# A change to a kernel

A Trainium2 kernel in Tile. Each change is traced through the code before it is run; then its result is given, and at the end why.

## The inputs

From the reference program:

~~~python
D_MODEL = 1024
BATCH = 1
SEQ = 1024
DEPTH = 2
N_META = 16
BLOCK_Q = 128
N_A_LAYERS = DEPTH // 2
N_B_LAYERS = DEPTH - N_A_LAYERS
SB_HEADS = 16
SB_HEAD_DIM = D_MODEL // SB_HEADS
DIFF_HEADS = 8
DIFF_QK_DIM = D_MODEL // DIFF_HEADS // 2
DIFF_V_DIM = 2 * DIFF_QK_DIM
ROPE_DIM = DIFF_QK_DIM // 4
ROPE_THETA = 500000.0
D_FF = 4 * D_MODEL
EPS = 1e-6
kernel_name = "yoco_stickbreak_diffattn_hybrid"
_drawn_inputs = setup_inputs
def setup_inputs(seed: int = 0) -> dict:
    key = jax.random.key(seed)
    ks = jax.random.split(key, 20)
    nrm = jax.random.normal
    f32 = jnp.float32
    def w(k, shape, fan_in):
        return nrm(k, shape, f32) * fan_in ** -0.5
    def gain(k, shape):
        return 1.0 + 0.05 * nrm(k, shape, f32)
    return {
        "x": nrm(ks[0], (BATCH, SEQ, D_MODEL), f32),
        "meta_tokens": nrm(ks[1], (N_META, D_MODEL), f32),
        "a_norm_g": gain(ks[2], (N_A_LAYERS, D_MODEL)),
        "a_w_qkv": w(ks[3], (N_A_LAYERS, D_MODEL, 3 * D_MODEL), D_MODEL),
        "a_w_o": w(ks[4], (N_A_LAYERS, D_MODEL, D_MODEL), D_MODEL),
        "kv_norm_g": gain(ks[5], (D_MODEL,)),
        "kv_w": w(ks[6], (D_MODEL, DIFF_HEADS * (2 * DIFF_QK_DIM + DIFF_V_DIM)), D_MODEL),
        "kv_k_norm_g": gain(ks[7], (2, DIFF_QK_DIM)),
        "b_norm_g": gain(ks[8], (N_B_LAYERS, D_MODEL)),
        "b_w_q": w(ks[9], (N_B_LAYERS, D_MODEL, DIFF_HEADS * 2 * DIFF_QK_DIM), D_MODEL),
        "b_q_norm_g": gain(ks[10], (N_B_LAYERS, 2, DIFF_QK_DIM)),
        "b_lambda": 0.1 * nrm(ks[11], (N_B_LAYERS, 4, DIFF_QK_DIM), f32),
        "b_subln_g": gain(ks[12], (N_B_LAYERS, DIFF_V_DIM)),
        "b_w_o": w(ks[13], (N_B_LAYERS, DIFF_HEADS * DIFF_V_DIM, D_MODEL), DIFF_HEADS * DIFF_V_DIM),
        "mlp_norm_g": gain(ks[14], (DEPTH, D_MODEL)),
        "mlp_w_in": w(ks[15], (DEPTH, D_MODEL, D_FF), D_MODEL),
        "mlp_w_out": w(ks[16], (DEPTH, D_FF, D_MODEL), D_FF),
    }
def setup_inputs(seed=0):
    import zlib
    import numpy as np
    out = dict(_drawn_inputs(seed))
    spreads = {}
    factors = {'kv_k_norm_g': 5.485, 'b_norm_g': 6.253, 'b_q_norm_g': 4.932, 'b_subln_g': 3.261}
    for name, (base, spread) in spreads.items():
        noise = np.random.default_rng([zlib.crc32(name.encode()), seed]).standard_normal(out[name].shape)
        drawn = base * np.exp(spread * noise) if base else spread * noise
        out[name] = __import__('jax').numpy.asarray(drawn.astype(out[name].dtype))
    for name, factor in factors.items():
        out[name] = (out[name] * factor).astype(out[name].dtype)
    return out
~~~

## The kernel

This version passes the check below. Parts that the changes do not touch are left out, as marked.

~~~python
import math
from contextlib import ExitStack
import concourse.bass as bass
import concourse.tile as tile
from concourse import mybir
from concourse._compat import with_exitstack
F32 = mybir.dt.float32
F32R = mybir.dt.float32r
BF16 = mybir.dt.bfloat16
AF = mybir.ActivationFunctionType
ALU = mybir.AluOpType
AX = mybir.AxisListType
PSUM = bass.MemoryType.PSUM
DRAM = bass.MemoryType.DRAM
P = 128
NM = 16
SEQ = 1024
T = NM + SEQ
D = 1024
KT = D // P
FF = 4 * D
# ... lines 22 to 25 left out
EPS = 1e-6
# ... lines 27 to 29 left out
NMF = 3
# ... lines 31 to 69 left out
def kernel_body(ctx: ExitStack, tc: tile.TileContext, inp, out):
# ... lines 71 to 73 left out
    def pool(name, bufs=1, stack=ctx, **kw):
# ... lines 75 to 105 left out
    def evac(o, i, ps=True, scale=None):
# ... lines 107 to 110 left out
        elif scale is None:
# ... lines 112 to 115 left out
    def scopy(o, i):
# ... lines 117 to 122 left out
        elif e == "v":
# ... lines 124 to 132 left out
    def mm(o, l, r, start, stop, **kw):
        return nc.tensor.matmul(o, lhsT=l, rhs=r, start=start, stop=stop, **kw)
    def tr(o, i, ident):
        return nc.tensor.transpose(out=o, in_=i, identity=ident)
    def pin(ins):
        tc.keep_in_program_order(ins)
    const = pool("const")
    dr = pool("dr", space=DRAM)
    cst = const.tile([P, C_D1], F32, name="cst")
    nc.sync.dma_start(out=cst, in_=inp["cst"][:, :C_D1])
    idf = cst[:, C_ID:C_ID + P]
    idr = const.tile([P, P], F32R, name="idr")
    nc.vector.tensor_copy(out=idr, in_=idf)
    idb = const.tile([P, 3, P], BF16, name="idb")
    nc.vector.tensor_copy(out=idb[:, 0, :], in_=idf)
    ones = const.tile([P, P], F32, name="ones")
    nc.gpsimd.memset(ones, 1.0)
    epst = const.tile([P, 1], F32, name="epst")
    nc.gpsimd.memset(epst, EPS)
    gains = const.tile([P, 48], F32, name="gains")
# ... lines 153 to 157 left out
    y_d = dr.tile([SEQ, D], F32, name="y_d")
    gqk = const.tile([P, 4, HD], F32, name="gqk")
# ... lines 160 to 162 left out
    nlam = const.tile([P, 1], F32, name="nlam")
    rsx = const.tile([P, 9], F32, name="rsx")
    BL = ((1, 2, 3, 0), (4, 5, 6), (7, 8))
# ... lines 166 to 168 left out
    def rstd_from(acc, n, pp, tp, r, tag):
        ps = pp.tile([P, 512], F32, tag="mm", name=f"rs_{tag}")
        mm(ps[:, :n], ones, acc, True, True)
        act(r, ps[:, :n], AF.Sqrt, scale=1.0 / D, bias=epst)
# ... lines 173 to 187 left out
    def mm3(ps, wh, wl, xh, xl, first, last):
        mm(ps, wh, xh, first, False)
        mm(ps, wh, xl, False, False)
        mm(ps, wl, xh, False, last)
# ... lines 192 to 206 left out
    def spans(lo, n):
        return [(c, max(lo, c0) - c0, min(lo + n, c0 + m) - max(lo, c0)) for c, (c0, m) in enumerate(CH)
# ... lines 209 to 217 left out
    def scores(pp, qa, qb, kk, n, msk, tag, wide):
        for c0, np_, w in score_pieces(n, wide):
            ps = pp.tile([P, 2 if wide else 1, 512], F32, tag="sc", name=f"sc_{tag}_{c0}")
            for j in range(np_):
# ... lines 222 to 224 left out
                mm(ps[:, j, :wp], qa, kk[:, s:s + wp], True, False, skip_group_check=True)
                mm(ps[:, j, :wp], qb, kk[:, s:s + wp], False, not diag, skip_group_check=True)
                if diag:
                    mm(ps[:, j, w - P:w], idb[:, 0, :], idb[:, msk, :], False, True, skip_group_check=True)
# ... lines 229 to 255 left out
    def put_o(sp, o, k, g, O):
        if O:
            done = 0
            for c, a, n in spans(NM + 256 * g, 256):
                src, s = o[:, done:done + n], slice(a, a + n)
# ... lines 261 to 294 left out
    with ExitStack() as st:
# ... lines 296 to 306 left out
        def proj_items(p):
# ... lines 308 to 316 left out
            def make(part):
                w = wts[part] = {}
                def load_w():
                    if p == 0 and first_w:
                        ws = first_w.pop(0)
                    else:
                        ws = pw.tile([P, KT, P], F32, tag="ws", bufs=2, name=f"ws{p}_{part}")
                        nc.sync.dma_start(out=ws, in_=wsrc[:, part * D + p * P:part * D + (p + 1) * P].rearrange("(k q) n -> q k n", q=P))
# ... lines 325 to 329 left out
                def item(c):
# ... lines 331 to 344 left out
                    if part < 2:
                        for h in range(2):
                            r = slice(h * HD, (h + 1) * HD)
# ... lines 348 to 362 left out
            def v_item():
                hi, lo, c, c0, n = later.pop(0)
# ... lines 365 to 394 left out
        def unit(p, h, g):
# ... lines 396 to 401 left out
            for bi in range(2):
                i = 2 * g + 1 + bi
                n = NM + P * i
                q = slice(bi * P, (bi + 1) * P)
# ... lines 406 to 415 left out
        def unit_av(p, h, g, w, fill):
# ... lines 417 to 421 left out
            def product(j, hi, lo):
                vs = d["v"][:, j, h].rearrange("q l e -> q (l e)")
                mm(acc, vs, hi, j == 1, False)
                mm(acc, vs, lo, False, False)
            weigh(sp, ps_tr, w, g, tag, zm, product, lambda z: mm(acc, d["vm"][:, h, :], z, False, True), fill)
# ... lines 427 to 433 left out
        def meta_scores(p, h):
            d = pair[p]
            ps = ps_av.tile([P, 256], F32, tag="av", name=f"zq{p}_{h}")
            mm(ps[:NM, :], d["qm", h], d["k2", h][:, 0:256], True, False)
            qb = swapped(d["qm", h], NM, "qbm", f"{p}_{h}")
            mm(ps[:NM, :], qb, d["k2", h][:, 0:256], False, True)
            nc.vector.tensor_scalar(out=zq[:, 2 * p + h, :], in0=ps[:NM, 0:NM], scalar1=rsa[0:NM, 0, 0:1], scalar2=None, op0=ALU.mult)
        def meta_queries():
# ... lines 442 to 460 left out
            for gr in range(2):
# ... lines 462 to 469 left out
                for l in range(2):
                    mm(ps[:, :P], vb, wb[:, l].rearrange("p h q -> p (h q)"), l == 0, l == 1)
# ... lines 472 to 481 left out
        CHV = [(c, 0, n) for c, (_, n) in enumerate(CH)]
# ... lines 483 to 498 left out
        def pump(t, need=()):
            while stream and (stream[0][0] < t or not done.issuperset(need)):
                _, q, i = stream.pop(0)
                if q is None:
                    i()
                    continue
# ... lines 505 to 532 left out
        def tokens(b):
# ... lines 534 to 536 left out
            xt = xbuf[-1][:n, b % 2, :D]
            nc.sync.dma_start(out=xt, in_=x_in[(b - 1) * P:b * P, :] if b else inp["meta_tokens"])
            if b in WLD:
                part = (1, 0, 2)[len(first_w)]
                first_w.append(pw.tile([P, KT, P], F32, tag="ws", bufs=2, name=f"ws0_{b}"))
                nc.sync.dma_start(out=first_w[-1], in_=wsrc[:, part * D:part * D + P].rearrange("(k q) n -> q k n", q=P))
            sq = sp.tile([P, T], F32, tag="kp", bufs=2, name=f"sq{b}")
            act(sq[:n, :D], xt, AF.Square, accum_out=rsa[:n, 0, b:b + 1])
            return xt
        def put_x(b, xt):
            n = P if b else NM
            t0 = NM + P * (b - 1) if b else 0
            c, off = [(c, t0 - c0) for c, (c0, m) in enumerate(CH) if c0 <= t0 < c0 + m][0]
# ... lines 550 to 557 left out
        def rms(c):
            b0, b1 = min(BL[c]), max(BL[c]) + 1
            r = rsa[:, 0, b0:b1]
            act(r, r, AF.Sqrt, scale=1.0 / D, bias=epst)
            nc.vector.reciprocal(out=r, in_=r)
            for i, v in ((1, 0.125), (2, -0.125)):
                nc.vector.tensor_scalar(out=rsa[:, i, b0:b1], in0=r, scalar1=v, scalar2=None, op0=ALU.mult)
            ps = ps_tr.tile([P, 512], F32, tag="tr", name=f"rb{c}")
            o = 0
            for b in range(b0, b1):
# ... lines 568 to 574 left out
        tc.keep_in_program_order(nc.scalar.preload_act_table_set("sqrt_and_others"))
# ... lines 576 to 595 left out
        for u, (p, h, g) in enumerate(units):
# ... lines 597 to 603 left out
            unit_av(p, h, g, ws_.pop(u), lambda x: pump(t - dt + dt * x))
            if p == 7 and not h and g == 0:
                meta_queries()
                WO = wo_part(NMF)
                fills = fill_items(KFA, O, CHV, lambda nm: sp.tile([P, 400], F32R, tag="phi", bufs=3, name=nm), ps_pj, WO, "a")
                stream += [(7 + FA0 + i * (FA1 - FA0) / len(fills), None, fi) for i, fi in enumerate(fills)]
# ... lines 610 to 615 left out
    def mlp_stage(li, WO, wo_src, wo_scale, O, views, kf, gcol, base, close_w, chunk_done, epilogue, bank_done):
# ... lines 617 to 631 left out
        def ps2(nm):
            return pp.tile([P, 2, 512], F32, tag="mm", name=nm)
        def ps1(nm):
            return ps2(nm)[:, 0]
        def wop(nm):
            return late["w"].tile([P, 2, 520], F32R, tag="wop", bufs=8, name=nm)
        def xblk(nm):
            return wop_.tile([P, 2, 4, nn], F32R, tag="wo", bufs=5, name=nm)
# ... lines 640 to 648 left out
        def step(m, v, k0):
            c, off, n = v
            t0 = CH[c][0] + off
            ps = ps1(f"op{tag}_{c}_{m}")
# ... lines 653 to 670 left out
        def rms_of(v):
            c, off, n = v
            ps = ps1(f"rs{tag}{c}")
            r = tp.tile([P, 4], F32, tag="r", bufs=3, name=f"r{tag}{c}")
            nf, rem = divmod(n, P)
            for i in range(nf + (rem > 0)):
                w = P if i < nf else rem
                ins = mm(ps[:w, 2 * i:2 * i + 2], accs[c][:, P * i:P * i + w], ones[:, 0:2], i == 0, i == nf + (rem > 0) - 1,
                         skip_group_check=True)
                if i == 0:
                    pin(ins)
            for w, i, k in [(P, 0, nf)] + ([(rem, nf, 1)] if rem else []):
                act(r[:w, i:i + k], ps[:w, 2 * i:2 * (i + k):2], AF.Sqrt, scale=1.0 / D, bias=epst[:w])
                nc.vector.reciprocal(out=r[:w, i:i + k], in_=r[:w, i:i + k])
            return r
        def normed(v, r):
            c, off, n = v
            ps = ps1(f"rb{tag}{c}")
# ... lines 689 to 697 left out
        def wo_load(m):
# ... lines 699 to 701 left out
            wo = xblk(f"wo{tag}_{m}").rearrange("p a b n -> p (a b n)")[:, :2048].rearrange("p (a k n) -> p a k n", a=2, n=P)
# ... lines 703 to 713 left out
        X7 = [{}, {}]
        def put(c, i, src):
            d = X7[c][i]
# ... lines 717 to 728 left out
        for v in views:
            load_hs(v, 0, NMF)
        for m in range(NMF, KT):
            if m == NMF + 2:
                load_hs(order[0], NMF, KT)
            wo_load(m)
        for v in order[1:]:
            load_hs(v, NMF, KT)
        for m in range(NMF):
# ... lines 738 to 744 left out
        def w_load(u):
            r = []
            for kh in range(2):
                t = raw(f"mws{tag}_{u}_{kh}")
                nc.sync.dma_start(out=t, in_=w_in[512 * kh:512 * kh + 512, 256 * u:256 * u + 256].rearrange("(k q) n -> q k n", q=P))
                r += [t[:, :, :P], t[:, :, P:]]
            raws[u] = r
        def w_split(u, i):
            a11, a21, a12, a22 = raws[u]
            s = {1: a11, 5: a21, 2: a12, 4: a22}.get(i)
            if i == 5:
                tt(a21, a21, a22, ALU.add)
            elif s is None:
                s = srow(f"s{i}{tag}_{u}")[:, :512].rearrange("p (k n) -> p k n", n=P)
                if i == 6:
                    sums[u] = s
                    tt(s, a21, a11, ALU.subtract)
                else:
                    tt(s, a22 if i == 7 else a12, sums[u], ALU.subtract)
            w = wop(f"w{i}{tag}_{u}")
            h, l = (w[:, x, :512].rearrange("p (k n) -> p k n", n=P) for x in range(2))
            acopy(h, s)
            tt(l, s, f(h), ALU.subtract)
            wops[u, i] = h, l
        def unit(u, parts, more):
            if u + 2 < NPAIR:
                w_load(u + 2)
            mc = late["mc"]
            U = {i: mc.tile([P, half], F32, tag="u", bufs=10, name=f"u{i}{tag}_{u}") for i in (1, 3, 5, 2, 4, 6, 7)}
            y12 = mc.tile([P, half], F32, tag="u", bufs=10, name=f"y{tag}_{u}")
            for pi, cs in enumerate(parts):
                last_part = pi == len(parts) - 1
                q1, q2, q3 = (ps2(f"mi{tag}_{u}_{pi}_{x}") for x in range(3))
                b1, b2, b3 = (q[:, cs[0]:cs[-1] + 1, :nn] for q in (q1, q2, q3))
                def s(t):
                    return t[:, cs[0] * nn:cs[-1] * nn + nn].rearrange("p (c n) -> p c n", n=nn)
                def relu2(o, x):
                    act(o, x, AF.Relu)
                    act(o, o, AF.Square)
                done = set()
                for pn, i in enumerate(PROD1):
                    q = {1: q1, 6: q1, 7: q1, 4: q1, 5: q2, 3: q3, 2: q3}[i]
                    h, l = wops[u, i]
                    for k in range(4):
                        for wi, (w, y) in enumerate(((h, 0), (h, 1), (l, 0))):
                            for c in cs:
                                ins = mm(q[:, c, :nn], w[:, k], X7[c][i][:, y, k], k == 0 and wi == 0 and i in (1, 5, 2, 3),
                                         k == 3 and wi == 2, skip_group_check=True)
                                if k == 0 and wi == 0 and c == cs[0]:
                                    pin(ins)
                    new = done | {i}
                    def now(*need):
                        return i in need and new >= set(need)
                    if i in (1, 6, 7):
                        acopy(s({1: U[1], 6: y12, 7: U[3]}[i]), b1)
                    if now(1, 2):
                        tt(s(U[1]), b3, s(U[1]), ALU.add)
                        relu2(s(U[1]), s(U[1]))
                    if now(6, 5):
                        tt(s(y12), b2, s(y12), ALU.add)
                    if now(7, 5):
                        tt(s(U[3]), b2, s(U[3]), ALU.add)
                        relu2(s(U[3]), s(U[3]))
                    if now(6, 5, 3):
                        tt(s(y12), b3, s(y12), ALU.add)
                        relu2(s(y12), s(y12))
                        tt(s(U[5]), s(y12), s(U[1]), ALU.subtract)
                    if now(6, 5, 3, 7):
                        tt(s(U[7]), s(U[3]), s(y12), ALU.subtract)
                        tt(s(U[6]), s(U[3]), s(U[5]), ALU.subtract)
                    if i == 4:
                        relu2(s(U[2]), b1)
                        tt(s(U[4]), s(U[2]), s(U[6]), ALU.subtract)
                    done = new
                    if last_part and u + 1 < NPAIR:
                        w_split(u + 1, PROD1[pn])
                    more(pi, pn)
            for i in (1, 3, 5, 7, 6, 2, 4):
                nc.sync.dma_start(out=u_d[:, u, i - 1, :half], in_=U[i])
        todo = []
        def work(n):
# ... lines 826 to 852 stand in the diff
        def second(pi, pn):
# ... lines 854 to 870 stand in the diff
            unit(u, ((0, 1),), lambda *a: None)
        st_x.close()
        st_wo.close()
        st_h, st_q = ExitStack(), ExitStack()
        hq = pool(f"hq{tag}", stack=st_h)
        rq = pool(f"rq{tag}", stack=st_q, side="right")
        wr = w_out.rearrange("(f a q) n -> a q f n", a=2, q=P)
        r11 = rq.tile([P, NPAIR, 512], F32, name=f"r11{tag}")
        ra = [act_pool.tile([P, n, 512], F32, tag=f"act{c}", name=f"ra{c}{tag}") for c, n in ((0, 12), (1, 12), (2, 8))]
        H = hq.tile([P, 8, D] if li else [P, KT, tok], F32, name=f"hq{tag}")
        def res(k, f0, n=1):
            return ra[2][:, 4 * k + f0 - 12:4 * k + f0 - 12 + n] if f0 >= 12 else ra[1 - k][:, f0:f0 + n]
        def load_q(mh, nh):
            for h in range(2):
                if li:
                    o = 512 * h + 256 * nh
                    pin(nc.sync.dma_start(out=H[:, 4 * h + 2 * nh:4 * h + 2 * nh + 2, 512 * mh:512 * mh + 512],
                                          in_=y_d[o:o + 256, 512 * mh:512 * mh + 512].rearrange("(b q) n -> q b n", q=P)))
                else:
                    s = slice(half * h + nn * nh, half * h + nn * nh + nn)
                    pin(nc.sync.dma_start(out=H[:, 4 * mh:4 * mh + 4, s], in_=h_d[:, 4 * mh:4 * mh + 4, s]))
        def load_w(k, f0):
            t, c0 = (r11[:, f0:f0 + 4], 0) if k < 0 else (res(k, f0, 4), 512)
            pin(nc.sync.dma_start(out=t, in_=wr[max(k, 0), :, f0:f0 + 4, c0:c0 + 512]))
        loads = {2: {4: [lambda: load_w(-1, 0)], 6: [lambda: load_w(-1, 4)], 8: [lambda: load_q(0, 0)],
                     10: [lambda: load_w(-1, 8)], 12: [lambda: load_w(-1, 12)], 14: [lambda: load_w(0, 0), lambda: load_w(1, 0)]},
                 1: {2: [lambda: load_w(0, 4), lambda: load_w(1, 4)], 6: [lambda: load_w(0, 8), lambda: load_w(1, 8)],
                     9: [lambda: load_q(0, 1)], 11: [lambda: load_w(0, 12), lambda: load_w(1, 12)]},
                 6: {4: [lambda: load_q(1, 1)], 8: [lambda: load_q(1, 0)]}}
        def half_add(mh, nh, x):
            if li:
                hv = H[:, 4 * (x // 2) + 2 * nh + x % 2, 512 * mh:512 * mh + 512]
            else:
                m, h = divmod(x, 2)
                hv = H[:, 4 * mh + m, half * h + nn * nh:half * h + nn * nh + nn]
            tt(hv, hv, pss[x], ALU.add)
        def operands(i, fi):
            a11, a21, a22 = r11[:, fi], res(0, fi)[:, 0], res(1, fi)[:, 0]
            bs = srow(f"b{tag}_{i}_{fi}")[:, :half]
            nc.sync.dma_start(out=bs, in_=u_d[:, fi, i - 1, :half])
            if i in (2, 3):
                if fi % 2 == 0:
                    late["a12"] = raw(f"a12{tag}_{i}_{fi}").rearrange("p a b -> p (a b)").rearrange("p (f n) -> p f n", n=512)
                    nc.sync.dma_start(out=late["a12"], in_=wr[1, :, fi:fi + 2, :512])
                a = late["a12"][:, fi % 2]
                if i == 3:
                    tt(a, a, a11, ALU.subtract)
            elif i == 7:
                a = srow(f"a{tag}_{i}_{fi}")[:, :512]
                tt(a, a22, a11, ALU.subtract)
            else:
                if i == 6:
                    tt(a21, a21, a22, ALU.add)
                    tt(a11, a21, a11, ALU.subtract)
                a = {1: a11, 6: a11, 4: a22, 5: a21}[i]
            w, b = wop(f"wa{tag}_{i}_{fi}"), wop(f"wb{tag}_{i}_{fi}")
            for t, s, n in ((w, a, 512), (b, bs, half)):
                acopy(t[:, 0, :n], s)
                tt(t[:, 1, :n], s, f(t[:, 0, :n]), ALU.subtract)
            return w, b
        def products(i, fi, x, w, b):
            first, last = fi == 0 and i in (2, 1, 5), fi == NPAIR - 1
            for wi, (p, q) in enumerate(((0, 0), (0, 1), (1, 0))):
                if li:
                    l, r = b[:, p, x * P:x * P + P], w[:, q, :512]
                else:
                    m, h = divmod(x, 2)
                    l, r = w[:, p, m * P:m * P + P], b[:, q, h * nn:h * nn + nn]
                mm(pss[x], l, r, first and wi == 0, last and wi == 2, skip_group_check=True)
        nb = 4 if li else 8
        for i in PROD2:
            if i in (2, 1, 5):
                qs = [ps2(f"mo{tag}_{i}_{x}") for x in range(nb // 2)]
                pss = [q[:, x, :512 if li else nn] for q in qs for x in range(2)]
            mh, nh = {2: (0, 0), 1: (0, 0), 6: (0, 1), 7: (1, 1), 4: (1, 0), 5: (1, 1), 3: (0, 1)}[i]
            held = 4 if i == PROD2[-1] else 0
            for fi in range(NPAIR - held):
                for fn in loads.get(i, {}).get(fi, ()):
                    fn()
                w, b = operands(i, fi)
                for x in range(nb):
                    products(i, fi, x, w, b)
                work(3)
            if held:
                work(len(todo))
                ops = [(fi, *operands(i, fi)) for fi in range(NPAIR - held, NPAIR)]
            for x in range(nb):
                if held:
                    for fi, w, b in ops:
                        products(i, fi, x, w, b)
                half_add(mh, nh, x)
                if held:
                    bank_done(x, mh, nh, H, mw)
            if i in (1, 4, 5, 3):
                todo = epilogue(i, mh, nh, H, mw, hq, ps1)
                if i == 3:
                    work(len(todo))
        st_q.close()
        st_w.close()
        st_h.close()
# ... lines 971 to 994 stand in the diff
    def row_a(H, mw, m, c, a, n):
        t0 = CH[c][0] + a
        hv = H[:, m, t0:t0 + n]
        acopy(XB[c][:, 0, m, a:a + n], hv)
        tt(XB[c][:, 1, m, a:a + n], hv, f(XB[c][:, 0, m, a:a + n]), ALU.subtract)
        acc = acc_["x"][:, t0:t0 + n]
        if t0 not in accd:
            act(acc, hv, AF.Square)
            accd.add(t0)
        else:
            sq = mw.tile([P, 520], F32, tag="s", bufs=5, name=f"sqx{t0}_{m}")[:, :n]
            act(sq, hv, AF.Square)
            tt(acc, acc, sq, ALU.add)
    def epilogue_a(i, mh, nh, H, mw, hq, ps1):
# ... lines 1009 to 1015 stand in the diff
        for c in range(3):
            XB.append(act_tile(c, "xb"))
        out_ = []
        for mh, nh in ((0, 0), (1, 0), (1, 1)):
            for h in range(2):
                t0 = 520 * h + 260 * nh
                for m in range(4 * mh, 4 * mh + 4):
                    out_ += [lambda m=m, s=s: row_a(H, mw, m, *s) for s in spans(t0, 260)]
                out_.append(lambda mh=mh, t0=t0: store(mh, t0))
        return out_
    def bank_done_a(x, mh, nh, H, mw):
        m, h = divmod(x, 2)
        for s in spans(520 * h + 260 * nh, 260):
            row_a(H, mw, 4 * mh + m, *s)
    mlp_stage(0, WO, inp["a_w_o"][0], None, O, CHV, KFA, G_M0, 0, stw.close, lambda *a: None, epilogue_a, bank_done_a)
    rebalance(EBB)
    BCH = [(0, NM, 384), (1, 0, 384), (2, 0, 256)]
    stw = stack()
    pw = pool("wb", stack=stw, side="right")
    with ExitStack() as st:
        sp = pool("sb", stack=st)
        ps_sc = pool("bsc", bufs=3, stack=st, space=PSUM)
        ps_tr = pool("btr", bufs=2, stack=st, space=PSUM)
        ps_av = pool("bav", bufs=1, stack=st, space=PSUM)
        ps_pj = pool("bpj", bufs=2, stack=st, space=PSUM)
        lpt = sp.tile([P, 4, HD], F32, tag="kn", bufs=2, name="lpt")
        nc.sync.dma_start(out=lpt, in_=inp["b_lambda"][0].partition_broadcast(P))
        lpr = sp.tile([P, 2, HD], F32, tag="kn", bufs=2, name="lpr")
        lsum = sp.tile([P, 2], F32, name="lsum")
        lv = lpt.rearrange("p (a b) d -> p a b d", b=2)
        tt(lpr, lv[:, :, 0, :], lv[:, :, 1, :], ALU.mult)
        nc.vector.tensor_reduce(out=lsum, in_=lpr, axis=AX.X, op=ALU.add)
        act(lsum, lsum, AF.Exp)
        tt(nlam, lsum[:, 1:2], lsum[:, 0:1], ALU.subtract)
        nc.vector.tensor_scalar(out=nlam, in0=nlam, scalar1=-LAM_INIT, scalar2=None, op0=ALU.add)
        zmeta = [sp.tile([P, 256], F32R, name=f"bzm{i}") for i in range(1)]
        vmeta = [sp.tile([P, 2, P], F32R, name=f"bvm{i}") for i in range(2)]
        xm = sp.tile([P, KT, 48], F32R, name="xm")
        for z in zmeta + vmeta + [xm]:
            nc.gpsimd.memset(f(z), 0.0)
        acopy(xm[:, :, 0:NM], f(XB[0][:, 0, :, 0:NM]))
        acopy(xm[:, :, 32:48], f(XB[0][:, 1, :, 0:NM]))
        wq, wkv = inp["b_w_q"][0], inp["kv_w"]
        heads = {}
        def rsqrt(v, n, tag, tg="n"):
            y = sp.tile([P, 8], F32, tag=f"{tg}y", bufs=2, name=f"ny{tag}")[:, :n]
            a = sp.tile([P, 8], F32, tag=f"{tg}a", bufs=2, name=f"na{tag}")[:, :n]
            act(y, v, AF.Ln)
            newton(y, v, a)
            return y
        def rope_block(h, b, ps, tm):
            tag = f"{h}_{b}"
            n = 6 if b == 1 else 4
            ss = sp.tile([P, 8], F32, tag="ss", bufs=2, name=f"ss{tag}")
            sq = sp.tile([P, 4, HD], F32, tag="sq", bufs=1, name=f"bsq{tag}")
            kn = sp.tile([P, 6, HD], F32, tag="kn", bufs=2, name=f"kn{tag}")
            raw = sp.tile([P, 4, HD], F32, tag="raw", bufs=2, name=f"raw{tag}")
            evac(raw.rearrange("p m d -> p (m d)"), ps[:, 0:2 * P], scale=rsx[:, b:b + 1])
            act(sq, raw, AF.Square)
            load["v"] += 60 + 1.04 * 4 * HD
            nc.vector.tensor_reduce(out=ss[:, 0:4], in_=sq, axis=AX.X, op=ALU.add)
            if b == 1:
                nc.vector.memset(ss[:, 4:6], 1.0)
                nc.gpsimd.memset(kn[:, 4:6], 1.0)
                for m in range(2):
                    act(sq[:NM, m], tm[:, m * HD:(m + 1) * HD], AF.Square, accum_out=ss[:NM, 4 + m:5 + m])
            nc.vector.tensor_scalar(out=ss[:, :n], in0=ss[:, :n], scalar1=1.0 / HD, scalar2=EPS, op0=ALU.mult, op1=ALU.add)
            y = rsqrt(ss[:, :n], n, tag)
            tt(kn[:, 0:4], raw, y[:, 0:4, None].to_broadcast([P, 4, HD]), ALU.mult)
            if b == 1:
                tt(kn[:NM, 4:6], tm[:, 0:P].rearrange("p (m d) -> p m d", d=HD), y[:NM, 4:6, None].to_broadcast([NM, 2, HD]), ALU.mult)
                ptt(kn[:, 4:6], kn[:, 4:6], gqk[:, 2:4], ALU.mult)
            ptt(kn[:, 0:4], kn[:, 0:4], gqk, ALU.mult)
            t0 = 0 if b == 1 else b
            cs = []
            for o in (C_COS, C_SIN):
                tab = cst[:, o:o + 80].rearrange("p (s e) -> p s e", e=8)
                cs.append(tab[:, t0:t0 + 1].to_broadcast([P, 4, 8]))
            x1, x2 = kn[:, 0:n, 0:8], kn[:, 0:n, 8:16]
            r = [sp.tile([P, 6, 8], F32, tag="rp", bufs=4, name=f"rp{i}_{tag}") for i in range(4)]
# ... lines 1096 to 1119 left out
        def b_items(h):
# ... lines 1121 to 1127 left out
            def load_w():
                for k in range(KT):
                    ws = pw.tile([P, 3 * P], F32, tag="ws", bufs=3, name=f"bws{h}_{k}")
                    for j, (src, col) in enumerate(((wq, h * P), (wkv, h * P), (wkv, D + h * P))):
# ... lines 1132 to 1134 left out
                    for s, gc in ((slice(0, P), G_Q), (slice(P, 3 * P), G_KV)):
# ... lines 1136 to 1142 left out
            def item(b):
# ... lines 1144 to 1146 left out
                if b == 0:
                    for k in range(KT):
                        wh, wl = W[k]
                        mm(ps[:48, P:], xm[:, k, :], wh[:, P:], k == 0, False)
                        mm(ps[:48, P:], xm[:, k, :], wl[:, P:], False, k == KT - 1)
# ... lines 1152 to 1154 left out
                    nc.vector.tensor_scalar(out=tm, in0=tm, scalar1=rsx[0:NM, 0:1], scalar2=None, op0=ALU.mult)
# ... lines 1156 to 1165 left out
                r = rsx[:, b:b + 1]
# ... lines 1167 to 1170 left out
        def b_unit(h, g):
# ... lines 1172 to 1179 left out
            for bi in range(2):
                i = 2 * g + 1 + bi
                n = NM + P * i
                q = slice(bi * P, (bi + 1) * P)
                e = []
                sm = sp.tile([P, 2, 8], F32, tag="mx", bufs=4, name=f"mx{tag}_{bi}")
                for m in range(2):
# ... lines 1187 to 1189 left out
                    for j, (ps, _, pw) in enumerate(pcs):
# ... lines 1191 to 1197 left out
                    for j, (ps, k0, pw) in enumerate(pcs):
# ... lines 1199 to 1213 left out
        def b_unit_av(h, g, w, fill):
# ... lines 1215 to 1218 left out
            def product(j, hi, lo):
                vh, vl = d["v"][:, j, 0, :], d["v"][:, j, 1, :]
                mm(acc, vh, hi, j == 1, False)
                mm(acc, vh, lo, False, False)
                mm(acc, vl, hi, False, False)
            def product_meta(z):
                mm(acc, d["vm"][:, 0, :], z, False, False)
                mm(acc, d["vm"][:, 1, :], z, False, True)
# ... lines 1227 to 1233 left out
        def head_sum(h, g):
# ... lines 1235 to 1238 left out
            for bi in range(2):
                mm(psq[:, 2 * bi:2 * bi + 2], d["sq"][g][:, bi * P:(bi + 1) * P], ones[:, 0:2], bi == 0, bi == 1, skip_group_check=True)
            vcopy(d["ss"][:, 2 * g:2 * g + 2], psq[:, 0:4:2], True)
        def head_norm(h, g0, g1):
            d = heads[h]
            q = slice(2 * g0, 2 * g1)
            ss, s0 = d["ss"][:, q], d["s0"][:, q]
            e = sp.tile([P, 8], F32, tag="oa", bufs=2, name=f"oe{h}_{g0}")[:, q]
            stt(e, s0, EPS, s0, ALU.mult, ALU.mult)
# ... lines 1248 to 1268 left out
        def pump(t, need=()):
            while stream and (stream[0][0] < t or any(n in stream for n in need)):
                n = stream.pop(0)
                _, h, late, b = n
                if h is None:
                    b()
                    continue
# ... lines 1276 to 1312 left out
        for u, (h, g) in enumerate(units):
# ... lines 1314 to 1317 left out
            b_unit_av(h, g, ws_.pop(u), lambda x: pump(h + frac[g] + (frac[g + 1] - frac[g]) * x))
            if h == HB - 1 and len(O) == 3 and WO is None:
# ... lines 1320 to 1322 left out
                stream += [(h + FB0 + i * (FB1 - FB0) / len(fills), None, 1, fi) for i, fi in enumerate(fills)]
# ... lines 1324 to 1327 left out
            elif h and not g:
# ... lines 1329 to 1334 left out
            if last and g in (1, 2):
                head_norm(h, g - 1, g)
                pend.append(g - 1)
                while len(O) == 3 and pend:
                    head_out(h, pend.pop(0), O)
# ... lines 1340 to 1349 left out
    def to_rows(hs, v, ps1, srow):
        c, off, n = v
        t0 = CH[c][0] + off - NM
        for b in range(t0 // P, (t0 + n) // P):
            for k4 in range(2):
                ps = ps1(f"ty{b}_{k4}")
# ... lines 1356 to 1363 left out
    def epilogue_b(i, mh, nh, H, mw, hq, ps1):
# ... lines 1365 to 1370 left out
_OUTS = [((1, SEQ, D), "float32")]
# ... lines 1372 to 1390 left out
~~~

## The check

Each version is built for the chip and then run in the instruction-level simulator with its race detector on. The run must end, and the outputs must be finite and agree with the reference within bounds. A version can fail by a data race, a semaphore race, a deadlock, NaN or inf, wrong values, a read of memory that it has not written, or a refusal by the build. The simulator fills memory that was never written with NaN and refuses most reads of bytes that still belong to an earlier tile. Tile gives a tile its slot at its first write; tiles of one tag take their slots in the order in which the code first writes them, while other ready work may be reordered; a deadlock over slots is found when the kernel is built.

## Change 1, to the kernel above

~~~diff
--- before.py
+++ after.py
@@ -826,27 +826,26 @@
             for _ in range(min(n, len(todo))):
                 todo.pop(0)()
         w_load(0)
-        w_load(1)
         splits = list(PROD1)
         for ci, v in enumerate(order):
             for m in range(NMF, KT):
                 step(m, v, 0)
-                if ci and m == NMF + 1:
+                if ci and m == NMF + 2 - ci:
                     chunk_done(hs, order[ci - 1], ps1, srow)
                     r = rms_of(order[ci - 1])
-                if ci and m == NMF + 2:
+                if ci and m == NMF + 3 - ci:
                     normed(order[ci - 1], r)
                     if ci == 2:
                         xa, xb = xact(1, 3, f"xa{tag}"), xact(2, 2, f"xb{tag}")
                         X7[1] = {1: xa[:, 0], 5: xa[:, 1], 2: xa[:, 2], 3: xb[:, 0], 6: xb[:, 1]}
+                        X7[1] |= {i: xblk(f"x{i}{tag}") for i in (7, 4)}
                         todo = ops7(1)
-                if ci == 1:
-                    for i in splits[:2 if m > NMF + 2 else 1]:
-                        w_split(0, splits.pop(0))
-                if ci == 2 and m > NMF + 1:
-                    work(2)
-        X7[1] |= {i: xblk(f"x{i}{tag}") for i in (7, 4)}
+                if ci and splits:
+                    w_split(0, splits.pop(0))
+                if ci == 2 and m > NMF:
+                    work(3)
         work(99)
+        w_load(1)
         st_h1.close()
         late["mc"] = pool(f"mc{tag}", stack=st_x, side="right")
         chunk_done(hs, order[2], ps1, srow)
@@ -854,17 +853,17 @@
             nonlocal todo
             if pi:
                 return
-            if pn == 1:
+            if pn == 2:
                 late["r"] = rms_of(order[2])
-            elif pn == 2:
+            elif pn == 3:
                 normed(order[2], late["r"])
                 st_tp.close()
                 xc = xact(0, 3, f"xc{tag}")
                 X7[0] = {1: xc[:, 0], 5: xc[:, 1], 2: xc[:, 2]} | {i: xblk(f"y{i}{tag}") for i in (3, 6, 7)}
                 X7[0][4] = pool(f"fb{tag}", stack=st_x, side="right").tile([P, 2, 4, nn], F32R, name=f"xd{tag}")
                 todo = ops7(0)
-            elif pn > 2:
-                work(3)
+            elif pn > 3:
+                work(4)
         unit(0, ((1,), (0,)), second)
         st_h0.close()
         for u in range(1, NPAIR):
@@ -971,24 +970,18 @@
         st_all.close()
     XB, accd, pend = [], set(), []
     acc_ = {}
-    def norms(ps1, c):
-        blocks = [(b, max(0, NM + P * (b - 1))) for b in BL[c]]
-        rs = ps1(f"rsx{c}")
-        for i, (b, o) in enumerate(blocks):
-            w = P if b else NM
-            mm(rs[:w, 2 * i:2 * i + 2], acc_["x"][:, o:o + w], ones[:, 0:2], i == 0, i == len(blocks) - 1, skip_group_check=True)
-        if c == 0:
-            tc.keep_in_program_order(nc.scalar.preload_act_table_set("natural_log_exp_and_others"))
-        full = [b for b in BL[c] if b]
-        b0 = full[0]
-        for p, q, i, k in ((P, slice(b0, b0 + len(full)), 0, len(full)), (NM, slice(0, 1), len(full), 1)):
-            if p == NM and c:
-                continue
-            v, y, t = (const.tile([P, 4], F32, tag="nx", bufs=6, name=f"nx{c}_{p}_{j}")[:p, :k] for j in range(3))
-            nc.vector.tensor_scalar(out=v, in0=rs[:p, 2 * i:2 * (i + k):2], scalar1=1.0 / D, scalar2=EPS,
+    def norms(ps1):
+        rs = ps1("rsx")
+        for b in range(9):
+            w, o = (P, NM + P * (b - 1)) if b else (NM, 0)
+            mm(rs[:w, 2 * b:2 * b + 2], acc_["x"][:, o:o + w], ones[:, 0:2], b == 0, b == 8, skip_group_check=True)
+        tc.keep_in_program_order(nc.scalar.preload_act_table_set("natural_log_exp_and_others"))
+        for p, q in ((P, slice(1, 9)), (NM, slice(0, 1))):
+            v, y, t = (const.tile([P, 8], F32, tag="nx", bufs=6, name=f"nx{p}_{j}")[:p, :q.stop - q.start] for j in range(3))
+            nc.vector.tensor_scalar(out=v, in0=rs[:p, 2 * q.start:2 * q.stop:2], scalar1=1.0 / D, scalar2=EPS,
                                     op0=ALU.mult, op1=ALU.add)
             ln = nc.scalar.activation(out=y, in_=v, func=AF.Ln)
-            if c == 0 and p == P:
+            if p == P:
                 tc.keep_in_program_order(ln)
             newton(y, v, t)
             nc.vector.tensor_copy(out=rsx[:p, q], in_=y)
@@ -1009,7 +1002,7 @@
         def store(mh, t0):
             nc.sync.dma_start(out=h_d[:, 4 * mh:4 * mh + 4, t0:t0 + 260], in_=H[:, 4 * mh:4 * mh + 4, t0:t0 + 260])
         if i == 3:
-            return [lambda c=c: norms(ps1, c) for c in range(3)] + [lambda h=h: store(0, 520 * h + 260) for h in range(2)]
+            return [lambda: norms(ps1)] + [lambda h=h: store(0, 520 * h + 260) for h in range(2)]
         if i != 5:
             return []
         acc_["x"] = hq.tile([P, T], F32, name="accx")
~~~

### Trace

1. The diff, hunk by hunk.
- Hunk 1: `w_load(1)` moves from before the `ci` loop to after `work(99)`. `rms_of` and `normed` move to `m == NMF+2-ci` and `NMF+3-ci`. The `xblk` tiles `X7[1][7]` and `X7[1][4]` (tag "wo", bufs=5) are now created before `ops7(1)`. The splits run for any `ci >= 1`, one per m. `work(2)` becomes `work(3)`, from `m > NMF`.
- Hunk 2: in `second`, `rms_of` moves to pn 2 and `normed` to pn 3. `work(4)` runs for pn > 3.
- Hunk 3: `norms` becomes one call over 9 blocks in one `ps1` bank. The "nx" tiles grow from [P,4] to [P,8].
- Hunk 4: the epilogue for i == 3 calls `norms` once.

2. Loop schedule, with NMF=3, KT=8, m=3..7.
- Old: for ci=1,2, rms at m=4 and normed at m=5. Splits at ci=1 were 1,1,1,2,2 = 7. Work at ci=2 ran for m=5,6,7, two items each, so 6 items before `work(99)`.
- New, ci=1: rms at m=4, normed at m=5, unchanged. Five splits, at m=3..7.
- New, ci=2: rms at m=3, normed at m=4. The last two splits fall at m=3,4, and `splits` is then empty, so all 7 are done before `unit(0)`.
- `r` is set at m=3 and used at m=4, in order. `rms_of(order[1])` needs chunk order[1] complete, and its steps ended with ci=1.
- Work runs at m=4,5,6,7, three items each, so up to 12 items precede `work(99)`, interleaved with the `step` calls.

3. Slots of tag "wo". `xblk` is `wop_.tile(..., tag="wo", bufs=5)`, and `wo_load(m)` takes one `xblk` per call. The loop `for m in range(NMF, KT): ... wo_load(m)` gives m=3..7, five tiles, which fill all five slots.
The printed lines do not show what `step(m, v, 0)` reads past its PSUM tile. The five loads are made once for three chunks, and the `ci` loop calls `step(m, v, 0)` for every chunk, so tile wo_m is held until step(m) of ci=2.
Slots therefore free in order: wo_3 after step(3), wo_4 after step(4), and so on. `x7` and `x4` need two free slots at their first writes.
Is a slot free in time? `todo` is built at m=4, after step(3) and step(4) of ci=2 have been traced. The first `work(3)` also comes after step(4). Both wo_3 and wo_4 then have all their readers earlier in program order. A first write of `x7` or `x4` waits only on earlier instructions, so no cycle forms with steps 5..7.
The moved line is needed because 12 items may reach `d = X7[c][i]` for i=7 or 4 before the loop ends. The keys now exist from m=4.

4. Later "wo" users. At pn 3, `second` takes `y3, y6, y7`, three more slots, freed by wo_5..7. The total is x7, x4 and three y tiles = 5, matching bufs=5. The tag's write order is wo_3..7, x7/x4, then y, as before.

5. The tiles xa and xb, `xact(1,3)` and `xact(2,2)`, are now created at m=4 rather than m=5, with steps 5..7 of ci=2 still to come. Could they reuse an act tag that the remaining steps read through O? The body of `xact` and the value of `order` are left out. In both versions the first work item comes before steps 6 and 7, and the only step newly placed after it is step 5. Steps 5, 6 and 7 run on the same chunk `v`, so any act tile that step 5 reads through `O` is equally held by steps 6 and 7. The shift adds no new kind of wait.

6. `w_load(1)` later. It writes `raw` tiles for u=1. The first reader is `w_split(u + 1, ...)` in `unit(0)` under `last_part`, after `raws[1]` is set. `unit(0)` opens with `w_load(2)`, so the order is still 0, 1, 2.
The bufs of `raw` are left out. Every reader of raws[0] (the seven splits) now precedes `w_load(1)`, which eases slot demand on that tag.

7. Splits spilling into ci=2. `w_split` takes `srow` tiles for i=6,7,3. `sums[u]` (i=6) stays live until the splits for 7 and 3, which read `sums[u]`. It may now be held across `chunk_done(hs, order[1], ps1, srow)` at ci=2, m=3, which also uses `srow`.
A slot goes to any free place in the pool, and one long-lived tile takes one slot. The similar line in `row_a` shows tag "s" with bufs=5, but the `srow` definition is left out. The other `srow` tiles have their readers right after their writes. In the old order `sums` already spanned `chunk_done` at ci=1, m=4 whenever 6 came early in PROD1. One held slot does not block the rest unless bufs is 1, and `w_split` for i=7 needs two at once, so bufs is at least 2.
The "wop" tag holds 7 tiles of bufs=8 before `unit(0)`, as before.

8. `second` runs only for pi=0, with pn=0..6.
- Old: work(3) at pn 3..6 gave a capacity of 12. New: work(4) at pn 4,5,6 also gives 12.
- Part pi=1 reads `X7[0]` after `more(0, 6)`, so the same number of items is drained before the first read.
- PSUM: q1..q3 are live, and `rms_of` and `normed` each take a `ps1` tile of tag "mm" at separate pn. This is one extra tile at a time, only shifted by one product.
- `st_tp.close()` still follows `normed`.

9. `norms`, the written-bits.
- b=0: w=16, o=0, columns 0:2, start=True.
- b=1: w=128, o=16, columns 2:4, no start.
- b=8: o=16+896=912, ending at 1040=T, columns 16:18.

The Trainium skill, "PSUM — Partial Sum Buffer", states that a first matmul clears the bits over the whole bank, but only on the 32-partition quadrants it writes. It also states that a matmul without that flag adds where the bit is set. With M=16, the b=0 matmul clears only partitions 0..31.
The old code used `BL[0] = (1, 2, 3, 0)`, so the 128-wide block came first and cleared all four quadrants. That ordering is gone.

10. Are the bits set on partitions 32..127, columns 2..17? `ps1("rsx")` takes a slot of tag "mm" in a pool that has just held the `mo` accumulators. Their `pss` outputs cover 128 partitions and columns 0..nn of each bank, with nn = 260 for li=0 (the 260-wide stores). Every matmul write sets those bits, and the reads by `half_add` do not clear them. The same page says the bits belong to physical PSUM and persist, and start all set.
Earlier users of any "mm" slot (mi, op) also wrote these columns on 128 partitions. Blocks 1..8 thus overwrite on partitions 0..31 and add onto stale sums on partitions 32..127. `skip_group_check=True` on the line turns off the group check.

11. The consequence. `v = rs/D + EPS` for p=P reads columns 2,4,..,16, giving 8 values. The sum of squares over D=1024 features is at least of order 1000. The stale values are MLP output partial sums of order a few units, finite because the bank was written. `v` stays positive, so `Ln` gives no NaN.
The relative error is about 1e-3 in `v` and half that in `rsx`. For q and k the factor cancels in the per-head norm, since `raw` is scaled and then normalised. For v, `r = rsx[:, b:b + 1]` scales each token's values, so the error survives per key. The kernel's hi/lo split arithmetic points to tight bounds, which an error near 1e-3 would exceed.
If the simulator treats the slot's bytes as belonging to the earlier tile, the accumulate would be refused as a stale read instead.

12. Remaining places. The p=NM part reads `rs[:16, 0:2:2]`, written by b=0. The "nx" tag now uses 6 tiles of bufs=6. `acc_["x"]` is complete after `bank_done` for i=3, which precedes the epilogue.

13. Weighing. The schedule changes close in steps 3 to 8, with some lines unseen. The fault in steps 9 and 10 occurs on every schedule: unflagged matmuls accumulate onto stale PSUM on 96 of 128 partitions. The forecast is finite but wrong values. A refused stale read comes second, and a pass is possible only if the bounds absorb the small error.

Verdict before the run: it gives wrong values (chance of passing: 17 in 100).

### Result

The version read memory that it had not written, or went out of bounds.

~~~text
RuntimeError: Attempt to read data for psum tensor rsx_17094 (id: 801) accessed memory that's potentially conflicting with
  - moa_5_0_15780 (line 633, id: 797)
~~~

## Trying a fix

Steps 9 and 10 found this: `norms` starts its group with the 16-row block `b == 0`. The refused read of `rsx_17094` is the accumulate onto bytes of `moa_5_0_15780`, from `ps2` (line 633). A full 128-partition block must carry `start`, with block 0 last.

~~~diff
--- before.py
+++ after.py
@@ -973,7 +973,7 @@
     def norms(ps1):
         rs = ps1("rsx")
-        for b in range(9):
+        for b in (*range(1, 9), 0):
             w, o = (P, NM + P * (b - 1)) if b else (NM, 0)
-            mm(rs[:w, 2 * b:2 * b + 2], acc_["x"][:, o:o + w], ones[:, 0:2], b == 0, b == 8, skip_group_check=True)
+            mm(rs[:w, 2 * b:2 * b + 2], acc_["x"][:, o:o + w], ones[:, 0:2], b == 1, b == 0, skip_group_check=True)
         tc.keep_in_program_order(nc.scalar.preload_act_table_set("natural_log_exp_and_others"))
         for p, q in ((P, slice(1, 9)), (NM, slice(0, 1))):
~~~

Block 1 now clears the bits of all four quadrants, so blocks 2 to 8 and the 16-row block 0 overwrite their own columns. Both reads then touch only freshly written values. The patch adds no tile and no space. What remains is a second fault in the moved loads, splits or norm steps, or in left-out lines; the run got as far as `norms` without one, so a pass is likely. Chance of passing: 88 in 100.

The patched version passed the check.

The run confirms that moving `start` to block 1 removes the refused read; it tests neither hunk 1 nor hunk 2 alone, and the patched version was not run on a chip. The patch cures the fault and gives up no overlap or part of the change. "with block 0 last" is not required: once a 128-row block has started the bank, block 0 may stand anywhere after it, since the blocks write separate columns whose bits are then clear. `rms_of` already starts with a 128-row block.

## Why change 1 failed

The Trainium skill, "PSUM — Partial Sum Buffer", gives the rule: a flagged matmul clears the written-bits of its bank only on the 32-partition quadrants it writes, and an unflagged one adds wherever the bit is set. Before the change, the order in `BL` put a 128-partition block first for each chunk.

By that page a chip would be harmed too: sums for 96 of 128 tokens per block gain stale values with no error raised (not run; size unmeasured).

The trace in hindsight. Steps 9 and 10 found the cause; the counts hold (o=912 for b=8, end 1040, 96 partitions). The error lies in steps 11 and 13. Step 11 wrote "If the simulator treats the slot's bytes as belonging to the earlier tile, the accumulate would be refused as a stale read instead", and step 13 ranked "A refused stale read comes second".

That condition was left open although the check's description points to it: the simulator "refuses most reads of bytes that still belong to an earlier tile". Step 10 had the reused "mm" slot, and an accumulate reads its destination. The refusal stops the run before any output is compared, so the refused read, not wrong values, is the failure that shows.

Step 11's sizes ("a few units", "about 1e-3") were assumed; no run shows them. Step 7 is also wrong that in the old order `sums` could span `chunk_done` at ci=1, m=4: only one split came before it, and 6 cannot be the first, since it uses the `a21` that split 5 sums and its product adds in `q1` onto that of 1. The hold across `chunk_done` at ci=2, m=3 would thus be new; with `PROD1` and `srow` left out, the patched run shows that nothing fails there. The schedule hunks, closed in steps 3 to 8, stand unchanged in the patched version.

To carry over. When several matmuls share one PSUM bank under a single start flag and are merged or reordered, check that the flagged one comes first and writes every quadrant where the others rely on it to clear the bits. Where an unflagged matmul adds onto a reused slot's old bytes, the check stops at that read, before any values are compared.
